# A change to a kernel

A Trainium2 kernel in raw Bass. Each change is traced through the code before it is run; then its result is given, and at the end why.

## The inputs

From the reference program:

~~~python
D_MODEL = 1024
BATCH = 1
SEQ = 1024
DEPTH = 1
GLA_HEADS = 4
GLA_DK = D_MODEL // 16
GLA_DV = D_MODEL // 8
GLA_RANK = 16
GLA_GATE_NORM = 16.0
ML_HEADS = 4
ML_DK = D_MODEL // 16
ML_DV = D_MODEL // 8
ML_CONV = 4
S5_GROUP = 16
S5_WIDTH = D_MODEL // 2
S5_GROUPS = S5_WIDTH // S5_GROUP
S5_STATE = 64
S5_DT_MIN = 0.001
S5_DT_MAX = 0.1
CHUNK = 64
FFN_HIDDEN = ((8 * D_MODEL + 767) // 768) * 256
N_BRANCH = 3
RMS_EPS = 1e-6
IN_SIZES = (
    GLA_HEADS * GLA_DK,
    GLA_HEADS * GLA_DK,
    GLA_HEADS * GLA_DV,
    GLA_RANK,
    GLA_HEADS * GLA_DV,
    ML_HEADS * ML_DK,
    ML_HEADS * ML_DK,
    ML_HEADS * ML_DV,
    ML_HEADS,
    ML_HEADS,
    ML_HEADS * ML_DV,
    S5_WIDTH,
    N_BRANCH * D_MODEL,
)
IN_DIM = sum(IN_SIZES)
DEPTH_2 = 2
MEM_LEN = 256
HEAD_DIM = 64
N_MIX_HEADS = D_MODEL // HEAD_DIM
N_MEM_HEADS = 4
N_TOK_HEADS = N_MIX_HEADS - N_MEM_HEADS
TOK_WIDTH = N_TOK_HEADS * HEAD_DIM
MEM_WIDTH = N_MEM_HEADS * HEAD_DIM
Q_LORA = 384
def setup_inputs(seed=0):
    out = dict(first_inputs(seed))
    for name, value in second_inputs(seed + 1).items():
        if name != "x":
            out[name + "_2"] = value
    return out
def setup_inputs(seed=0):
    import zlib
    import numpy as np
    out = dict(_drawn_inputs(seed))
    spreads = {}
    factors = {'ml_conv_b': 6.677,
     'ml_i_b': 7.322,
     's5_lam_re': 200.0,
     's5_glu_b': 8.0,
     'branch_gate_b': 8.0,
     'mla_q_norm_2': 8.0,
     'mla_kv_norm_2': 8.0,
     'lru_conv_b_2': 20.096,
     'lru_b_rgate_2': 64.0,
     'lru_b_igate_2': 56.961,
     'ln_g_2': 40.268,
     'ln_b_2': 21.52}
    for name, (base, spread) in spreads.items():
        noise = np.random.default_rng([zlib.crc32(name.encode()), seed]).standard_normal(out[name].shape)
        drawn = base * np.exp(spread * noise) if base else spread * noise
        out[name] = jnp.asarray(drawn.astype(out[name].dtype))
    for name, factor in factors.items():
        out[name] = (out[name] * factor).astype(out[name].dtype)
    return out
~~~

## The kernel

This version passes the check below. Parts that the changes do not touch are left out, as marked.

~~~python
import math
from contextlib import ExitStack
import numpy as np
import concourse.bass as bass
from concourse import mybir
F32 = mybir.dt.float32
F32R = mybir.dt.float32r
I32 = mybir.dt.int32
BF16 = mybir.dt.bfloat16
ACT = mybir.ActivationFunctionType
ALU = mybir.AluOpType
AX = mybir.AxisListType
P = 128
D = 1024
T = 1024
DT = D // P
HALF = 512
# ... lines 18 to 30 left out
HK = FT // 2
# ... lines 32 to 34 left out
MEM = 256
# ... lines 36 to 43 left out
    at = 0
# ... lines 45 to 56 left out
    at = 0
# ... lines 58 to 64 left out
    def __init__(self, sem, n=0):
        self.sem, self.n = sem, n
    def at(self, k):
        return self.sem, self.n + k
class Link:
    def __init__(self, eng, count):
        self.eng, self.count, self.k, self.i, self.per = eng, count, 0, None, 0
# ... lines 72 to 84 left out
class Part:
    def __init__(self, sp=None, pe=None, act=None, dve=None, pool=None):
        self.sp, self.pe, self.act, self.dve, self.pool = sp, pe, act, dve, pool
        self.left = ()
# ... lines 89 to 92 left out
        first = min(waiting, key=lambda w: w[:2])
        yield first[0]
        at = next(first[2], None)
# ... lines 96 to 104 left out
def build(nc, a):
    ctx = ExitStack()
    with ctx:
        names = {}
        spans = []
        def sb_in(scope, name, shape, dt=F32, high=False):
            names[name] = names.get(name, 0) + 1
            name = f"{name}_sb{names[name]}"
            size = -(-int(np.prod(shape[1:])) * 4 // 32) * 32
            edges = sorted(spans)
            holes = list(zip([SBUF_LO] + [e for _, e in edges], [b for b, _ in edges] + [SBUF_HI]))
            fits = [(lo, hi) for lo, hi in holes if hi - lo >= size]
            assert fits, (name, size, holes)
            at = (fits[-1][1] - size) // 32 * 32 if high else fits[0][0]
            span = (at, at + size)
            spans.append(span)
            scope.callback(spans.remove, span)
            return nc.alloc_sbuf_tensor_at(name, shape, dt, offset=at)
# ... lines 123 to 130 left out
        def split_in(scope, name, n, cols=T, high=False):
# ... lines 132 to 135 left out
        def sem_again(name):
            return spare.pop(0) if spare else sem(name)
        def over(counts):
            for count, times in counts:
                spare.append(Count(count.sem, count.n + times))
        ps = ctx.enter_context(nc.psum_tensor("ps", [P, 8, HALF], F32))
# ... lines 142 to 154 left out
        def C(name, lo=0, hi=None):
# ... lines 156 to 173 left out
        pe_s, pe_o, act_p, dve_o = sem("pe_s"), sem("pe_o"), sem("act_p"), sem("dve_o")
# ... lines 175 to 207 left out
        def linear(nm, kt, rhs, plan, emit, own=None, ntok=T, split_to=None, aside=None,
                   aside_act=None):
# ... lines 210 to 348 left out
        def token_major(chunks, cols, kt, lhs, dest, aside=None, aside_act=None):
# ... lines 350 to 415 left out
        def side_by_side(*parts):
            parts = (refill(),) + parts
            for p in parts:
                left.extend(p.left)
            with nc.Block() as block:
                @block.sync
                def _(sp):
                    together([p.sp(sp) for p in parts if p.sp])
                @block.tensor
                def _(pe):
                    together([p.pe(pe) for p in parts if p.pe])
                @block.scalar
                def _(act):
                    link = Link(act, act_own)
                    together([p.act(act, link) for p in parts if p.act])
                    link.close()
                @block.vector
                def _(dve):
                    link = Link(dve, dve_own)
                    together([p.dve(dve, link) for p in parts if p.dve])
                    link.close()
                @block.gpsimd
                def _(pool):
                    link = Link(pool, pool_own)
                    together([p.pool(pool, link) for p in parts if p.pool])
                    link.close()
# ... lines 442 to 467 left out
        PAIRS = ((4, 5), (6, 7))
# ... lines 469 to 475 left out
        def dense(at, nm, kt, rhs, plan, emit, banks, pace=1.0, store=None, jobs=None, needs=None, due=None,
# ... lines 477 to 526 left out
            def on_pe(pe):
                there = set()
# ... lines 529 to 590 left out
        def dense_tokens(at, lhs, dest, banks, pace=1.0, store=None):
            s0, base = stream["slot"], pe_done.n
            step = 3 * MM * pace
            jobs = []
# ... lines 595 to 658 left out
        def statistic(at, total, ready, banks, width, dg, st, root=True):
# ... lines 660 to 705 left out
        tokens = lambda h: slice(h * HALF, (h + 1) * HALF)
        LATE_HALVES = [(u, (0, 1)) for u in range(4)] + [(u, (h,)) for h in range(2) for u in range(4, 8)]
        EARLY_HALVES = [(u, (h,)) for h in range(2) for u in range(4)]
        def split_block(n, src, parts, mul=None, func=None):
# ... lines 710 to 746 left out
        def begin(transfers):
            with nc.Block() as block:
                @block.sync
                def _(sp):
                    for count, dst, src in transfers:
                        sp.dma_start(dst, src).then_inc(count.sem, 16)
                        count.n += 16
# ... lines 754 to 767 left out
        H = split_in(h_scope, "h", DT)
# ... lines 769 to 788 left out
        from_h = moving(H)
# ... lines 790 to 797 left out
        with ExitStack() as scope:
# ... lines 799 to 808 left out
                sem("norm1_squares"), sem("norm1_sums"), sem("norm1_scaled"), sem("norm1_biased"), sem("norm1_hi"),
# ... lines 810 to 822 left out
            S, at = [], 0.0
# ... lines 824 to 838 left out
            FOLDED = S[-1] + 3.0
# ... lines 840 to 1081 left out
            def there(k, h):
# ... lines 1083 to 1090 left out
            heads_in = dense(H0, 5, 8, from_h, ["act", "act", "dve", "dve", "act"], emit, PAIRS,
                             jobs=[(u, (h,)) for h in range(2) for u in range(4)] + [(4, (0, 1))], needs=there,
                             due={0: H0, 1: max(H0, FOLDED + 16.0)}, keep=1)
# ... lines 1094 to 1169 left out
        def gate_to_memory(at, b, outbox, banks, pace, keep=0):
            def emit(e, link, m, cols, tile, src):
                return nc.scalar.activation(tile, src, ACT.Sigmoid, bias=V("gate_b", 8 * b + m))
            part = dense(at, 8, 8, from_h, ["act"] * 8, emit, banks, pace, (outbox, lambda m: gates_out[b][:, m]),
                         keep=keep)
            gates_written[b] = part.written
            return part
        def merge_part(at, n, b, parts, scope, outbox, banks, pace=1.0, split_to=None, jobs=None, needs=None, keep=1):
# ... lines 1178 to 1191 left out
            if split_to:
                hi_s, lo_s = sem("merged_hi"), sem("merged_lo")
# ... lines 1194 to 1230 left out
        with ExitStack() as s2:
# ... lines 1232 to 1255 left out
            def scores():
# ... lines 1257 to 1312 left out
                def on_pool(pool, link):
# ... lines 1314 to 1316 left out
                    for lev in range(7):
                        for c4 in quads:
# ... lines 1319 to 1322 left out
                            for a_ in range(2):
# ... lines 1324 to 1326 left out
                                _, early = split_level(ke[:, a_, cols], lev)
# ... lines 1328 to 1330 left out
                def on_dve(dve, link):
# ... lines 1332 to 1357 left out
                    def arguments(lev):
# ... lines 1359 to 1361 left out
                        late, early = split_level(flat_cum, lev)
# ... lines 1363 to 1413 left out
        with ExitStack() as s2:
# ... lines 1415 to 1428 left out
            mean_s, root_s, diag_s, spread_t, normed_s = (sem("gla_mean"), sem("gla_root"), sem("gla_diagonal"),
# ... lines 1430 to 1578 left out
        with ExitStack() as s2:
# ... lines 1580 to 1583 left out
            gated_s, hi_s, part_s = sem("gla_gated"), sem("gla_hi"), sem("gla_lo")
# ... lines 1585 to 1589 left out
            gate = dense(0.0, 4, 8, from_h, ["act"] * 4, emit, PAIRS)
# ... lines 1591 to 1654 left out
            late = late_modulation(s2, 8.0, 4.2)
# ... lines 1656 to 1663 left out
        spilled = nc.dram_tensor("spilled_sum", (P, DT, T), F32, kind="Internal").ap()
# ... lines 1665 to 1670 left out
        with ExitStack() as scope:
# ... lines 1672 to 1689 left out
            S = sb_in(scope, "s5_state", [P, 2, 4, P])
# ... lines 1691 to 1707 left out
            def states():
# ... lines 1709 to 1716 left out
                def on_pe(pe):
                    for q in range(4):
# ... lines 1719 to 1754 left out
                        for d in range(STEPS):
                            for lo in (0, HALF):
                                first = max(lo, d * P)
# ... lines 1758 to 1971 left out
        with ExitStack() as scope:
# ... lines 1973 to 1995 left out
            hi_s, lo_s = sem_again("s5_hi"), sem_again("s5_lo")
            gated_s, hi2_s, lo2_dve, lo2_pool = (sem_again("s5_gated"), sem_again("s5_gated_hi"), sem_again("s5_gated_lo_dve"),
# ... lines 1998 to 2017 left out
            def activation():
                def on_act(act, link):
                    for h in range(2):
                        for t in range(4):
                            yield 0.1 if h == 0 else 1.0 + 0.6 * t
                            nc.scalar.activation(YP[0][:, t, tokens(h)], Y[:, h, t], ACT.Copy).then_inc(hi_s.sem, 1)
                def on_dve(dve, link):
                    for h in range(2):
                        for t in range(4):
                            yield 0.2 if h == 0 else 4.5 + 0.6 * t
                            dve.wait_ge(*hi_s.at(4 * h + t + 1))
                            nc.vector.tensor_tensor(YP[1][:, t, tokens(h)], Y[:, h, t],
                                                    YP[0][:, t, tokens(h)].bitcast(F32), ALU.subtract).then_inc(lo_s.sem, 1)
                return Part(None, None, on_act, on_dve)
            def there(k, h):
# ... lines 2033 to 2333 left out
        MP = split_in(mp_scope, "merged_parts", DT)
# ... lines 2335 to 2355 left out
        H = MP
        from_h = moving(H)
# ... lines 2358 to 2362 left out
        with ExitStack() as scope:
# ... lines 2364 to 2576 left out
            def there(k, h):
                return [(lo_pool_s if k % 2 else lo_dve_s).at((8 * h + k) // 2 + 1)]
            hidden = dense(mixed.end, 4, 8, from_h, ["act", "dve"] * 2, emit, PAIRS, jobs=EARLY_HALVES, needs=there,
                           keep=1, pauses=pauses_at(ends[1]))
# ... lines 2581 to 2591 left out
        with ExitStack() as scope:
            turned = [split_in(scope, f"ffn_t{i}", 4, HALF) for i in range(1, 5)]
            S = sb_in(scope, "ffn_weight_sums", [P, 4, 4 * P])
# ... lines 2595 to 2597 left out
            gate = sb_in(scope, "ffn_gate", [P, T])
            early = sb_in(early_scope, "ffn_hidden_early", [P, 3, HALF], high=True)
# ... lines 2600 to 2620 left out
            first = dense(0.0, 4, 8, from_h, ["act", "dve"] * 2, emit, PAIRS, keep=4)
# ... lines 2622 to 2707 left out
            def products():
# ... lines 2709 to 2797 left out
                def on_dve(dve, link):
                    tt = nc.vector.tensor_tensor
                    def sums():
                        for g in range(WINO):
# ... lines 2802 to 2812 left out
                            tt(S[:, 2], raw_of(g, 0, 0), raw_of(g, 1, 0), ALU.subtract).then_inc(sums_s.sem, 1)
                    def results():
                        for g in range(WINO):
# ... lines 2816 to 2823 left out
                            tt(gate[:, tokens(0)], bank(1), copies[:, 0], ALU.add).then_inc(pre_s.sem, 1)
# ... lines 2825 to 2827 left out
                            tt(gate[:, tokens(1)], bank(3), copies[:, 2], ALU.add).then_inc(pre_s.sem, 1)
# ... lines 2829 to 2835 left out
                            tt(out[:, tokens(1)], out[:, tokens(1)], gate[:, tokens(1)], ALU.mult).then_inc(made_s.sem, 1)
# ... lines 2837 to 2841 left out
                            tt(out[:, tokens(0)], out[:, tokens(0)], gate[:, tokens(0)], ALU.mult).then_inc(made_s.sem, 1)
# ... lines 2843 to 2873 left out
        H = tuple(sb_over(f"h2_{part}", [P, DT, T], F32R, hid_at + n * DT * T * 4) for n, part in enumerate(("hi", "lo")))
        from_h = moving(H)
        c = sb_over("latents", [P, 5, T], F32, hid_at + 2 * DT * T * 4)
        with ExitStack() as scope:
# ... lines 2878 to 2901 left out
            copied_s, added_s, turned_s = sem_again("ffn_copied"), sem_again("ffn_added"), sem_again("ffn_turned")
# ... lines 2903 to 2929 left out
            def low_weight(vec, count, j):
                vec.tensor_tensor(flat4(half_slot(w_lo, j)), weight_of(j), flat4(half_slot(w_hi, j)).bitcast(F32),
                                  ALU.subtract).then_inc(count.sem, 1)
# ... lines 2933 to 2940 left out
            def passes():
                def on_pe(pe):
                    for j, (p, k) in enumerate(steps):
# ... lines 2944 to 2948 left out
                        if k == 0:
                            if p in (2, 3, 4):
                                pe.wait_ge(*copied_s.at(4 * (p - 1)))
                            if p == 5:
                                pe.wait_ge(*added_s.at(4))
                            if p == 6:
                                pe.wait_ge(*added_s.at(8))
                                pe.wait_ge(*copied_s.at(16))
# ... lines 2957 to 2974 left out
                def on_act(act, link):
# ... lines 2976 to 3010 left out
                    def copies():
                        for p, to, h in ((0, 0, 1), (1, 4, 0), (2, 0, 0), (4, 4, 1)):
                            for m in range(4):
                                yield done_at(HK * (p + 1) - 1) + (0.1 + 0.7 * m if p < 4 else 1.2 + 1.8 * m)
                                act.wait_ge(pe_done.sem, base + HK * (p + 1))
                                nc.scalar.activation(X2[:, to + m, tokens(h)], ps[:, 4 * (p % 2) + m], ACT.Copy
                                                     ).then_inc(copied_s.sem, 1)
# ... lines 3018 to 3029 left out
                def on_dve(dve, link):
# ... lines 3031 to 3038 left out
                    def weight_sums():
                        for p in SUMMED:
                            for k in range(HK):
# ... lines 3042 to 3045 left out
                                if p == 4:
                                    used = j - 4 if k >= 4 else j - HK
                                    dve.wait_ge(*low_of(used))
# ... lines 3049 to 3074 left out
                    def results():
                        for n in range(16):
# ... lines 3077 to 3080 left out
                            dve.wait_ge(*copied_s.at((12, 8, 4, 16)[n // 4]))
# ... lines 3082 to 3139 left out
                def hidden_again(sp):
                    for n, (h, lo, hi) in enumerate(chunks):
                        yield -1.0 if n < 4 else 2.2 * (n - 3) if n < 12 else 17.6 + 3.5 * (n - 11)
                        for k in range(lo, hi):
                            count = kept_s[k % 2]
                            sp.wait_ge(count.sem, count.n - 16 * (HK - 1 - k // 2) if k > 1 else count.n)
# ... lines 3146 to 3152 left out
            def residual(h, A, ready, bank):
                cols, pace = tokens(h), (2.8, 1.7)[h]
                def on_sp(sp):
                    def fetch():
                        for t in range(8):
# ... lines 3158 to 3164 left out
                            sp.dma_start(x1r[:, n % 4], spilled[:, t, cols]).then_inc(x1_s[n % 4].sem, 16)
                    def keep():
                        for t in range(8):
                            yield A + pace * t + 3.0
                            sp.wait_ge(*res_s.at(8 * h + t + 1))
                            sp.dma_start(spilled[:, t, cols], X2[:, t, cols]).then_inc(stored.sem, 16)
# ... lines 3171 to 3213 left out
                def on_act(act, link):
                    for t in range(8):
                        yield A + pace * t + 2.2
                        act.wait_ge(*res_s.at(8 * h + t + 1))
                        nc.scalar.activation(H[0][:, t, cols], X2[:, t, cols], ACT.Copy).then_inc(hi_s.sem, 1)
                return Part(on_sp, None, on_act, on_dve, on_pool)
            parts = [passes()]
            H_AT = [e + 15.0 for e in ends]
# ... lines 3222 to 3226 left out
            def there(k, h):
# ... lines 3228 to 3231 left out
            latents = dense(ends[1], 4, 8, from_h, ["act"] * 4, emit, PAIRS, jobs=EARLY_HALVES, needs=there,
                            due=[ends[1], H_AT[1] + 13.0], keep=1)
            def kept(sp):
# ... lines 3235 to 3257 left out
        def attention(iters, U, dq, keys_n, scale, q_of, k_of, v_of, out_of, sfx, rounded, project=None, gating=None,
                      opening=None):
            causal = project is not None
# ... lines 3261 to 3273 left out
            jobs = []
# ... lines 3275 to 3309 left out
            with ExitStack() as scope:
# ... lines 3311 to 3313 left out
                rec = sb_in(scope, "att_rec" + sfx, [P, HALF])
# ... lines 3315 to 3326 left out
                with nc.Block() as block:
# ... lines 3328 to 3334 left out
                    if causal:
                        @block.sync
                        def _(sp):
# ... lines 3338 to 3341 left out
                            def to_row(u):
                                if u >= 2:
                                    sp.wait_ge(*row_in.at(16 * (u - 1)))
                                sp.wait_ge(dve_free.sem, b_e["dve"] + after["dve"][at[("R", u, 0)]])
# ... lines 3346 to 3359 left out
                        def _(pool):
# ... lines 3361 to 3369 left out
                            for kind, u in seq:
# ... lines 3371 to 3377 left out
                                if kind == "R" and u and u % 2 == 0:
                                    gating.low(pool, u // 2 - 1)
                                    pool.wait_ge(dve_o.sem, b_do + 2 * u)
# ... lines 3381 to 3386 left out
                    def _(pe):
                        def body(i):
# ... lines 3389 to 3404 left out
                            def weigh(n):
                                u, t, s = steps[n]
                                lo, hi = span(t, s)
                                g = 2 * u + t
                                pe.wait_ge(act_p.sem, val(i, len(steps), b_p + n + 1))
                                if s == 0 and (g >= 2 or i is not None):
                                    pe.wait_ge(dve_o.sem, val(i, 2 * U, b_do + g - 1))
# ... lines 3412 to 3416 left out
                            def maxima(u, b):
# ... lines 3418 to 3423 left out
                                if causal:
                                    n_keys = (b + 1) * P
                                    for lo in range(0, n_keys, HALF):
                                        hi = min(lo + HALF, n_keys)
# ... lines 3428 to 3441 left out
                                nc.tensor.matmul(pair_of(("R", u, 0))[0:CH, 0:P], mx[:, u % 2], ident, start=True,
                                                 stop=True).then_inc(pe_done.sem, 1)
                            for kind, u in seq:
# ... lines 3445 to 3461 left out
                                if kind == "S":
# ... lines 3463 to 3467 left out
                                    mine = [n for n, st in enumerate(steps) if st[0] == u]
                                    for n in mine:
                                        _, t, s = steps[n]
                                        lo, hi = span(t, s)
# ... lines 3472 to 3495 left out
                                        if causal and u + 1 < U:
                                            if 2 <= n - mine[0] < 2 + CH:
                                                maxima(u + 1, n - mine[0] - 2)
                                    if causal and u + 1 < U:
                                        to_rows(u + 1)
                                    weigh(mine[-1])
                        looped(pe, body)
                    @block.scalar
                    def _(act):
                        if causal:
# ... lines 3506 to 3515 left out
                        def body(i):
                            for kind, u in seq:
# ... lines 3518 to 3527 left out
                                if kind == "S":
                                    for n, (u2, t, s) in enumerate(steps):
                                        if u2 != u:
                                            continue
                                        lo, hi = span(t, s)
                                        act.wait_ge(pe_s.sem, val(i, len(steps), b_s + n + 1))
                                        if n >= PR or i is not None:
                                            act.wait_ge(pe_o.sem, val(i, len(steps), b_o + n - PR + 1))
                                        nc.scalar.activation(pr[n % PR][:, 0:hi - lo], ps[:, 4 + n % 2, 0:hi - lo],
                                                             ACT.Exp, scale=scale).then_inc(act_p.sem, 1)
                                        if causal and u + 1 < U and n == step_at[(u, 0, 1)]:
                                            take_part(i, "V", u + 1)
                                        if causal and n == step_at[(u, 1, 0)] and 0 < u < U - 1:
                                            round_slot(act, i, s0 + u + 1 + RING, U)
                                        if causal and u % 2 == 0 and n == step_at[(u, 1, 4)]:
                                            gating.high(act, u // 2)
                        if not causal:
                            together([refilled.act(act, None)])
                        looped(act, body)
                    dve_links = U * ((2 if causal else 0) + 2)
                    @block.vector
                    def _(dve):
                        link = Link(dve, dve_own)
                        if causal:
                            opening.constants(dve)
                        def take_maxima(i, u, b):
                            j = at[("A", u, b)]
                            dve.wait_ge(pe_done.sem, val(i, J, base + j + 1))
                            if causal:
# ... lines 3557 to 3563 left out
                        def normalise(i, u, t, between=()):
                            mine = slice(64 * (u % 2), 64 * (u % 2) + 64)
                            other = slice(64 - 64 * (u % 2), 128 - 64 * (u % 2))
                            dve.wait_ge(pe_o.sem, val(i, len(steps), b_o + step_at[(u, t, last(t))] + 1))
                            for b in between:
                                n = HALF // len(between)
                                cols = slice((b - between[0]) * n, (b - between[0] + 1) * n)
                                ins = nc.vector.reciprocal(rec[mine, cols], ps[other, 6 + t, cols])
                                if b < between[-1]:
                                    take_maxima(i, u + 1, b)
                            if not between:
                                ins = nc.vector.reciprocal(rec[mine], ps[other, 6 + t])
                            link(ins)
                            nc.vector.tensor_tensor(out_of(i, u)[:, HALF * t:HALF * (t + 1)], ps[mine, 6 + t],
                                                    rec[mine], ALU.mult).then_inc(dve_o.sem, 1)
                            dve.wait_ge(dve_o.sem, val(i, 2 * U, b_do + 2 * u + t + 1))
                        def body(i):
                            late = None
                            if i is not None:
                                link.loop(i, dve_links)
                            for kind, u in seq:
                                if kind == "P":
# ... lines 3586 to 3589 left out
                                    for t in range(2):
                                        link(nc.vector.tensor_tensor(rec[64:96], pair[j % 2][96:128, tokens(t)],
                                                                     rot[96:128, tokens(t)], ALU.mult))
                                        link(nc.vector.tensor_tensor(q_[:, tokens(t)], q_[:, tokens(t)], rec[64:96],
# ... lines 3594 to 3596 left out
                                if kind == "A":
                                    for b in range(CH if causal else 2):
                                        take_maxima(i, u, b)
                                if kind == "R":
                                    j = at[("R", u, 0)]
                                    dve.wait_ge(pe_done.sem, val(i, J, base + j + 1))
                                    if causal:
# ... lines 3604 to 3609 left out
                                                                ALU.mult).then_inc(dve_free.sem, 1)
                                if kind == "S":
                                    if causal and u + 1 < U:
                                        for b in range(2):
                                            take_maxima(i, u + 1, b)
                                        normalise(i, u, 0, range(2, 6))
                                        for b in range(5, CH):
                                            take_maxima(i, u + 1, b)
# ... lines 3618 to 3624 stand in the diff
                        if iters > 1:
                            assert link.k == dve_links
                        dve_own.n += link.k * iters
            pe_done.n += J * iters
            act_free.n += after["act"][-1] * iters
            dve_free.n += after["dve"][-1] * iters
            pe_s.n += len(steps) * iters
            pe_o.n += len(steps) * iters
            act_p.n += len(steps) * iters
            dve_o.n += 2 * U * iters
            if causal:
                stream["slot"] += U * iters
                over([(row_s, 16 * U), (row_in, 16 * U), (low_s, 2 * U)])
        def closing_norm(layer, z_parts, x, x_loaded, needs, kept, split, scope):
# ... lines 3639 to 3643 left out
            rest_mean = sb_in(scope, "ln_rest_mean", [P, 2, HALF])
# ... lines 3645 to 3649 left out
            narrow_s, moment_s, mdiag_s, var_s, root_s, rdiag_s, mean_s, inverse_s, copied_s, cen_dve_s, cen_pool_s = (
# ... lines 3651 to 3660 left out
            out = dense(0.0, 8, 8, moving(z_parts), ["dve"] * 8, emit, PAIRS, jobs=LATE_HALVES, needs=needs)
# ... lines 3662 to 3724 left out
            def moments(h, A):
                cols = tokens(h)
                chunks = HALF // P
                def on_pe(pe):
# ... lines 3729 to 3739 left out
                    nc.tensor.matmul(ps[:, h], ones, dg[:, h, 0].rearrange("p c j -> p (c j)"), start=True, stop=True
                                     ).then_inc(mean_s.sem, 1)
# ... lines 3742 to 3748 left out
                def on_dve(dve, link):
# ... lines 3750 to 3755 left out
                    link(nc.vector.tensor_tensor(st[:, h, 2], st[:, h, 0], st[:, h, 0], ALU.mult))
                    nc.vector.scalar_tensor_tensor(st[:, h, 2], st[:, h, 1], EPS, st[:, h, 2], ALU.add, ALU.subtract
                                                   ).then_inc(var_s.sem, 1)
                    yield A + 4.0
                    dve.wait_ge(*root_s.at(h + 1))
                    link(nc.vector.reciprocal(st[:, h, 3], st[:, h, 3]))
                    diagonal(1, st[:, h, 3]).then_inc(rdiag_s.sem, 1)
# ... lines 3763 to 3770 stand in the diff
                    nc.scalar.activation(st[:, h, 3], st[:, h, 2], ACT.Sqrt).then_inc(root_s.sem, 1)
                    yield A + 4.3
                    act.wait_ge(*mean_s.at(h + 1))
                    nc.scalar.activation(rest_mean[:, h], ps[:, h], ACT.Copy).then_inc(copied_s.sem, 1)
                def on_pool(pool, link):
                    for t in range(4, 8):
                        yield A + 5.2 + 1.3 * (t - 4)
                        if t == 4:
                            pool.wait_ge(*copied_s.at(h + 1))
                        nc.gpsimd.tensor_tensor(x[:, t, cols], x[:, t, cols], rest_mean[:, h], ALU.subtract
                                                ).then_inc(cen_pool_s.sem, 1)
                return Part(None, on_pe, on_act, on_dve, on_pool)
            def normed(h, A, ready, bank):
                cols = tokens(h)
                def on_sp(sp):
                    for t in range(8):
                        yield A + 1.3 * t + 3.0
                        sp.wait_ge(*biased_s.at(8 * h + t + 1))
                        sp.dma_start(kept[:, t, cols], x[:, t, cols]).then_inc(stored.sem, 16)
                def on_dve(dve, link):
                    for t in range(10):
                        yield A + 1.3 * t
                        n = 8 * h + t
                        if t < 8:
                            if t == 0:
                                dve.wait_ge(*ready)
                            dve.wait_ge(*(cen_dve_s.at(4 * h + t + 1) if t < 4 else cen_pool_s.at(4 * h + t - 3)))
# ... lines 3798 to 3825 left out
            ready_at = [end + 3.2 + 8.0 for end in ends]
            for h in range(2):
                parts += [moments(h, ends[h] + 3.2), normed(h, ready_at[h], inverse_s.at(h + 1), 2 + h)]
            there = lambda k, h: [(lo_pool_s if k % 2 else lo_dve_s).at((8 * h + k) // 2 + 1)]
            stored.n += 16 * 16
            used = [(acc_s, 3), (shift_s, 1), (pre_s, 8), (sq_s, 16), (acc2_s, 14), (sum_s, 6), (scaled_s, 16), (biased_s, 16),
                    (narrow_s, 2), (moment_s, 2), (mdiag_s, 2), (var_s, 2), (root_s, 2), (rdiag_s, 2), (mean_s, 2),
# ... lines 3833 to 3852 stand in the diff
        posi = sb_in(rope_scope, "rope_pos", [P, T], I32)
        posi_at = spans[-1][0]
        begin([(loaded, posi[up], a["pos"])])
        g_scope = ctx.enter_context(ExitStack())
        z_scope = ctx.enter_context(ExitStack())
        closing_out = nc.dram_tensor("closing_gate", (P, DT, T), F32, kind="Internal").ap()
        mem_z_out = nc.dram_tensor("mem_heads", (P, 2, T), F32, kind="Internal").ap()
        mem_rows_out = nc.dram_tensor("mem_maxima", (MEM_HEADS * CH, P), F32, kind="Internal").ap()
        mem_z_s = sem_again("mem_heads_written")
        with ExitStack() as scope:
# ... lines 3863 to 3896 left out
            with ExitStack() as s2:
# ... lines 3898 to 3911 left out
                sq_s, acc_s, app_s, hi_s, lo_s, roped = (sem_again("latent_squares"), sem_again("latent_sums"),
# ... lines 3913 to 3926 left out
                first = dense(0.0, 4, 8, from_h, ["act", "dve", "act", "act"], emit, PAIRS)
                def emit(e, link, m, cols, tile, src):
                    return nc.scalar.activation(tile, src, ACT.Silu)
                closing = dense(first.end, 8, 8, from_h, ["act"] * 8, emit, (6, 7), 1.33,
                                (outbox, lambda m: closing_out[:, m]), keep=1)
                def latent_norm(at, tiles, weight, banks, spread):
                    n = len(tiles)
                    def on_act(act, link):
                        for t in tiles:
                            yield at + 1.6 * (t - tiles[0])
                            if t == 4:
                                act.wait_ge(act_free.sem, first.freed[0])
# ... lines 3939 to 3946 left out
                    def on_dve(dve, link):
# ... lines 3948 to 3953 left out
                        for t in tiles:
# ... lines 3955 to 3957 left out
                            if t >= 2:
                                dve.wait_ge(*lo_s.at(t - 1))
                            nc.vector.scalar_tensor_tensor(tmp[t % 2][:], c[:, t], V(weight, t - tiles[0]),
                                                           pair[banks[0] // 2], ALU.mult, ALU.mult).then_inc(app_s.sem, 1)
                    def on_pool(pool, link):
                        for t in tiles:
                            yield at + 18.5 + 3.0 * (t - tiles[0])
                            pool.wait_ge(*hi_s.at(t + 1))
                            nc.gpsimd.tensor_tensor(c_lo[:, t], tmp[t % 2][:], c_hi[:, t].bitcast(F32), ALU.subtract
                                                    ).then_inc(lo_s.sem, 1)
# ... lines 3968 to 3979 left out
                rec = sb_over("mem_rec", [P, HALF], F32, ang_at + 8 * MEM)
# ... lines 3981 to 3988 left out
                def memory_heads(A, S, pace, ready):
# ... lines 3990 to 4063 left out
                    def on_dve(dve, link):
# ... lines 4065 to 4074 left out
                        for u in range(MEM_HEADS):
                            mine = slice(64 * (u % 2), 64 * (u % 2) + 64)
                            other = slice(64 - 64 * (u % 2), 128 - 64 * (u % 2))
                            for t in range(2):
# ... lines 4079 to 4081 left out
                                nc.vector.tensor_tensor(qm[0:64, u, tokens(t)], ps[mine, 4 + t], rec[mine], ALU.mult
# ... lines 4083 to 4085 left out
                free_now = [lo_s.at(5), app_s.at(5), mean.done, (act_free.sem, first.freed[3]), (dve_free.sem, first.freed[1])]
                side_by_side(first, closing, Part(None, None, rope_sines, rope), *parts,
                             memory_heads(64.0, 86.0, 4.1, free_now))
                mem_z_s.n += 64
                emptied = [(count.sem, count.n) for count in outbox.sems] + [(mem_z_s.sem, mem_z_s.n)]
                over([(sq_s, 5), (acc_s, 3), (app_s, 5), (hi_s, 5), (lo_s, 5), (km_s, 16), (vm_s, 16), (qk_s, 4), (max_s, 9),
# ... lines 4092 to 4096 left out
                Z = sb_in(z_scope, "z", [P, DT, T], high=True)
                z_at = spans[-1][0]
            cqs, ckvs = ((c_hi[:, lo:hi], c_lo[:, lo:hi]) for lo, hi in ((0, 3), (3, 5)))
            g = sb_in(g_scope, "gate2", [P, DT, T], high=True)
            g_at = spans[-1][0]
            H = sb_over("z0_hi", [P, DT, T], F32R, g_at), sb_over("z0_lo", [P, DT, T], F32R, z_at)
# ... lines 4103 to 4112 left out
            class Opening:
                done = constants_s
                def loads(self, sp):
                    self.emptied(sp)
                    sp.dma_start(g[:], closing_out).then_inc(g_s.sem, 16)
                    sp.dma_start(Z[:, 6:8], mem_z_out).then_inc(g_s.sem, 16)
# ... lines 4119 to 4133 left out
            def project(pe, i, u, pair_of, s0):
# ... lines 4135 to 4138 left out
                for part, parts, first, kt in (("Q", cqs, 0, 3), ("K", ckvs, 3, 2)):
                    o = pair_of((part, u, 0))
                    for k in range(kt):
                        mm = three(tile(first + k), [moving(parts)(0, k, h) for h in range(2)],
# ... lines 4143 to 4169 left out
            gated_s, hi_s, lo_s = sem_again("z0_gated"), sem_again("z0_hi"), sem_again("z0_lo")
            class Gating:
                order = [6, 7, 0, 1, 2, 3, 4]
                def one(self, pool, m):
                    nc.gpsimd.tensor_tensor(Z[:, m], Z[:, m], g[:, m], ALU.mult).then_inc(gated_s.sem, 1)
                def first(self, pool):
# ... lines 4176 to 4182 left out
                def high(self, act, step):
                    for n, m in self.tiles(step):
                        act.wait_ge(*gated_s.at(n + 1))
                        nc.scalar.activation(H[0][:, m], Z[:, m], ACT.Copy).then_inc(hi_s.sem, 1)
                def low(self, pool, step):
                    for n, m in self.tiles(step):
                        pool.wait_ge(*hi_s.at(n + 1))
                        nc.gpsimd.tensor_tensor(H[1][:, m], Z[:, m], H[0][:, m].bitcast(F32), ALU.subtract
                                                ).then_inc(lo_s.sem, 1)
            attention(1, TOK_HEADS, QK, T, QK ** -0.5, lambda u: qh[:, u % 2], lambda u: kh[:, u % 2],
                      lambda u, s: vh[:, u % 2, s],
                      lambda i, u: Z[64 * (u % 2):64 * (u % 2) + 64, u // 2],
                      "_t", lambda u: (qr[:, u % 2], kr[:, u % 2]), project=project, gating=Gating(),
                      opening=Opening())
            over([(constants_s, 1), (keys_s, 2)])
        lru_scope = ctx.enter_context(ExitStack())
        pairs_scope = ctx.enter_context(ExitStack())
        g_mem = sb_in(lru_scope, "lru_closing_mem", [P, 2, T], high=True)
        qm_pairs = sb_in(pairs_scope, "lru_qm_pairs", [P, 2, T], high=True)
        pairs_at = spans[-1][0]
# ... lines 4203 to 4224 stand in the diff
            z_at = spans[-1][0]
            z_hi = sb_in(z_scope, "z_hi", [P, DT, T], F32R)
            zhi_at = spans[-1][0]
            z_lo = sb_over("z_lo", [P, DT, T], F32R, z_at)
            r, ig = (sb_over(name, [P, 2, T], F32, zhi_at + n * 2 * T * 4) for n, name in enumerate(("lru_r", "lru_i")))
            gw = sb_over("lru_gate_w", [P, 2 * SLOT, P], F32, zhi_at + 4 * T * 4)
            gr = sb_over("lru_closing", [P, 2, T], F32, zhi_at + 6 * T * 4)
# ... lines 4232 to 4241 left out
            gated_s, hi_s, lo_s = sem_again("lru_gated"), sem_again("lru_z_hi"), sem_again("lru_z_lo")
# ... lines 4243 to 4246 left out
            inputs = dense(0.0, 6, 8, from_h, ["act"] * 6, emit, PAIRS)
# ... lines 4248 to 4251 left out
            def emit(e, link, m, cols, tile, src):
                if m >= 2:
                    link.eng.wait_ge(*gated_s.at(m - 1))
                return nc.scalar.activation(gr[:, m % 2], src, ACT.Silu)
            closing = dense(C0, 6, 8, from_h, ["act"] * 6, emit, PAIRS, 1.34, keep=1)
            closing_in = closing.freed
            def recurrence():
# ... lines 4259 to 4277 left out
                def on_act(act, link):
# ... lines 4279 to 4282 left out
                    for t in range(6):
# ... lines 4284 to 4293 left out
                        nc.scalar.activation(Z[:, t], r[:, t % 2], ACT.Tanh).then_inc(tanh_s.sem, 1)
# ... lines 4295 to 4298 left out
                        nc.scalar.activation(Z[:, t], Z[:, t], ACT.Sqrt, scale=-1.0).then_inc(sqrt_s.sem, 1)
# ... lines 4300 to 4304 left out
                def on_dve(dve, link):
# ... lines 4306 to 4337 left out
                    def share():
                        for t in range(6):
# ... lines 4340 to 4343 left out
                            nc.vector.scalar_tensor_tensor(Z[:, t], xc[:, t % 2], 1.0, Z[:, t], ALU.add, ALU.mult
# ... lines 4345 to 4354 left out
            def gating():
                at = [closing.job_end[(m, (0, 1))] for m in range(6)]
                def gated(dve):
                    for m in range(6):
# ... lines 4359 to 4361 left out
                        nc.vector.tensor_tensor(Z[:, m], Z[:, m], gr[:, m % 2], ALU.mult).then_inc(gated_s.sem, 1)
                def rest(dve):
                    for m in range(3):
                        yield max(at[m] + 5.0, R_END + 1.5 + 0.3 * m)
                        dve.wait_ge(*hi_s.at(m + 1))
                        nc.vector.tensor_tensor(z_lo[:, m], Z[:, m], z_hi[:, m].bitcast(F32), ALU.subtract
                                                ).then_inc(lo_s.sem, 1)
                def on_act(act, link):
                    for m in range(3):
# ... lines 4371 to 4374 left out
                        act.wait_ge(*gated_s.at(m + 1))
                        nc.scalar.activation(z_hi[:, m], Z[:, m], ACT.Copy).then_inc(hi_s.sem, 1)
# ... lines 4377 to 4380 left out
            rec = sb_over("lru_mem_rec", [P, HALF], F32, raw_at + 8 * T)
# ... lines 4382 to 4406 left out
            def memory_heads(A, S, pace):
# ... lines 4408 to 4515 left out
                def heads(dve, link):
# ... lines 4517 to 4530 left out
                    for u in range(MEM_HEADS):
                        mine, other = half_of(u), half_of(u + 1)
# ... lines 4533 to 4549 left out
            X3 = sb_in(scope, "x3", [P, DT, T], high=True)
            x3_parts = ((0, 1), (1, 2), (2, 4), (4, 8))
            x3_s = [sem_again(f"x3_loaded{n}") for n in range(4)]
            def load_x3(sp):
                yield -5.0
                for count, (lo, hi) in zip(x3_s, x3_parts):
                    sp.dma_start(X3[:, lo:hi], spilled[:, lo:hi]).then_inc(count.sem, 16)
            parts, *_ = closing_norm(1, (z_hi, z_lo), X3, {lo: count.at(16) for count, (lo, hi) in zip(x3_s, x3_parts)},
                                     lambda k, h: [lo_s.at(k + 1)] if k >= 3 else [], a["out"], None, scope)
            def kept(sp):
# ... lines 4560 to 4562 left out
            def last_tiles():
                def on_dve(dve, link):
                    yield -4.0
                    nc.vector.tensor_tensor(qm_pairs[:, 1], qm_pairs[:, 1], g_mem[:, 1], ALU.mult).then_inc(gated_s.sem, 1)
                    for m in range(3, 8):
                        yield -3.0 + 0.1 * m
                        dve.wait_ge(*hi_s.at(m + 1))
                        nc.vector.tensor_tensor(z_lo[:, m], made(m), z_hi[:, m].bitcast(F32), ALU.subtract
                                                ).then_inc(lo_s.sem, 1)
                def on_act(act, link):
                    for m in range(3, 8):
                        yield -4.0 + 0.1 * m
                        if m == 7:
                            act.wait_ge(*gated_s.at(7))
# ... lines 4577 to 4594 left out
    both = lambda x, y: [h for two in zip(x, y) for h in two]
    none = [[np.zeros((P, P), np.float32)] * 4]
    halves = a00 + none + both(a10, a11) + a00 + a01 + both(a00, a10) + a01 + a11
    tiles = [t for h in halves for t in h]
# ... lines 4599 to 4614 left out
    at, parts = 0, []
# ... lines 4616 to 4661 left out
        at, n = VEC[name]
# ... lines 4663 to 4683 left out
        at, n = CONST[name]
# ... lines 4685 to 4711 left out
        tiles = np.stack(tiles).reshape(-1, SLOT, P, P)
# ... lines 4713 to 4740 left out
~~~

## The check

Each version is built for the chip and then run in the instruction-level simulator with its race detector on. The run must end, and the outputs must be finite and agree with the reference within bounds. A version can fail by a data race, a semaphore race, a deadlock, NaN or inf, wrong values, a read of memory that it has not written, or a refusal by the build. The simulator fills memory that was never written with NaN and refuses most reads of bytes that still belong to an earlier tile.

## Change 1, to the kernel above

~~~diff
--- before.py
+++ after.py
@@ -3618,7 +3618,7 @@
                                     else:
                                         normalise(i, u, 0)
                                     late = u
-                                if late is not None and (kind == "R" or (kind == "S" and u == U - 1)):
+                                if late is not None and (kind == "R" or (kind == "S" and u == U - 1 and not causal)):
                                     normalise(i, late, 1)
                                     late = None
                         looped(dve, body)
@@ -3763,8 +3763,8 @@
                     for t in range(4):
                         yield A + 4.9 + 0.7 * t
                         if t == 0:
-                            dve.wait_ge(*copied_s.at(h + 1))
-                        nc.vector.tensor_tensor(x[:, t, cols], x[:, t, cols], rest_mean[:, h], ALU.subtract).then_inc(cen_dve_s.sem, 1)
+                            dve.wait_ge(*mean_s.at(h + 1))
+                        nc.vector.tensor_tensor(x[:, t, cols], x[:, t, cols], ps[:, h], ALU.subtract).then_inc(cen_dve_s.sem, 1)
                 def on_act(act, link):
                     yield A + 3.0
                     act.wait_ge(*var_s.at(h + 1))
@@ -3833,20 +3833,28 @@
                     (inverse_s, 2), (copied_s, 2), (cen_dve_s, 8), (cen_pool_s, 8)]
             return parts, ready_at, there, used + ([(hi_s, 16), (lo_dve_s, 8), (lo_pool_s, 8)] if split else
                                                    [(hi_s, 0), (lo_dve_s, 0), (lo_pool_s, 0)])
-        def last_products(tiles, z, g, hi, lo, gated_s, hi_s, lo_s, first):
+        def last_tile(z, g, hi, lo, rec, gated_s, hi_s, lo_s, first):
+            mine, other, h1 = slice(64, 128), slice(0, 64), tokens(1)
+            def gate(h):
+                return nc.vector.tensor_tensor(z[:, tokens(h)], z[:, tokens(h)], g[:, tokens(h)], ALU.mult
+                                               ).then_inc(gated_s.sem, 1)
             def on_dve(dve, link):
-                for n, m in enumerate(tiles):
-                    yield -4.0 + 2.0 * n
-                    nc.vector.tensor_tensor(z[:, m], z[:, m], g(m), ALU.mult).then_inc(gated_s.sem, 1)
-                for n, m in enumerate(tiles):
-                    yield -1.0 + 1.0 * n
-                    dve.wait_ge(*hi_s.at(first + n + 1))
-                    nc.vector.tensor_tensor(lo[:, m], z[:, m], hi[:, m].bitcast(F32), ALU.subtract).then_inc(lo_s.sem, 1)
+                yield -8.0
+                gate(0)
+                link(nc.vector.reciprocal(rec[mine], ps[other, 7]))
+                nc.vector.tensor_tensor(z[mine, h1], ps[mine, 7], rec[mine], ALU.mult).then_inc(dve_o.sem, 1)
+                dve.wait_ge(dve_o.sem, dve_o.n)
+                gate(1)
+                for h in range(2):
+                    yield -3.0 + h
+                    dve.wait_ge(*hi_s.at(first + h + 1))
+                    nc.vector.tensor_tensor(lo[:, tokens(h)], z[:, tokens(h)], hi[:, tokens(h)].bitcast(F32), ALU.subtract
+                                            ).then_inc(lo_s.sem, 1)
             def on_act(act, link):
-                for n, m in enumerate(tiles):
-                    yield -2.5 + 2.0 * n
-                    act.wait_ge(*gated_s.at(first + n + 1))
-                    nc.scalar.activation(hi[:, m], z[:, m], ACT.Copy).then_inc(hi_s.sem, 1)
+                for h in range(2):
+                    yield -7.0 + 3.5 * h
+                    act.wait_ge(*gated_s.at(first + h + 1))
+                    nc.scalar.activation(hi[:, tokens(h)], z[:, tokens(h)], ACT.Copy).then_inc(hi_s.sem, 1)
             return Part(None, None, on_act, on_dve)
         up = slice(64, 128)
         rope_scope = ctx.enter_context(ExitStack())
@@ -4203,22 +4211,29 @@
         from_h = moving(H)
         with ExitStack() as scope:
             X3 = sb_in(scope, "x3", [P, DT, T])
-            x3_s = sem_again("x3_loaded")
-            begin([(x3_s, X3[:], spilled)])
+            x3_parts = ((0, 1), (1, 2), (2, 4), (4, 8))
+            x3_s = [sem_again(f"x3_loaded{n}") for n in range(4)]
+            def load_x3(sp):
+                yield -8.0
+                for count, (lo, hi) in zip(x3_s, x3_parts):
+                    sp.dma_start(X3[:, lo:hi], spilled[:, lo:hi]).then_inc(count.sem, 16)
             parts, ready_at, there, used = closing_norm(
-                0, H, X3, {0: (x3_s.sem, x3_s.n)}, lambda k, h: [lo_s.at(8)] if k == 5 else [], spilled, H, scope)
+                0, H, X3, {lo: count.at(16) for count, (lo, hi) in zip(x3_s, x3_parts)},
+                lambda k, h: [lo_s.at(8 + h)] if k == 5 else [], spilled, H, scope)
+            last_rec = sb_in(scope, "att_last_rec", [P, HALF])
             def emit(e, link, m, cols, tile, src):
                 if m < 2:
                     return nc.scalar.activation(qm_pairs[:, m, cols], src, ACT.Copy)
                 return nc.scalar.activation(g_mem[:, m - 2, cols], src, ACT.Silu)
-            early = dense(ready_at[0] + 6.0, 4, 8, from_h, ["act"] * 4, emit, PAIRS, jobs=EARLY_HALVES, needs=there,
-                          due=[at + 6.0 for at in ready_at], keep=1)
+            out_end = ready_at[1] - 11.2
+            early = dense(out_end + 0.3, 4, 8, from_h, ["act"] * 4, emit, PAIRS, jobs=EARLY_HALVES, needs=there,
+                          due=[out_end + 0.3, out_end + 22.0], keep=1)
             def kept(sp):
                 yield early.end
                 sp.wait_ge(stored.sem, stored.n)
-            side_by_side(last_products((5,), Z, lambda m: g[:, m], H[0], H[1], gated_s, hi_s, lo_s, 7), *parts, early,
-                         Part(kept))
-            over(used + [(gated_s, 8), (hi_s, 8), (lo_s, 8)])
+            side_by_side(Part(load_x3), last_tile(Z[:, 5], g[:, 5], H[0][:, 5], H[1][:, 5], last_rec, gated_s, hi_s, lo_s, 7),
+                         *parts, early, Part(kept))
+            over(used + [(gated_s, 9), (hi_s, 9), (lo_s, 9)] + [(x, 16) for x in x3_s])
         z0_scope, z_scope = z_scope, ctx.enter_context(ExitStack())
         with ExitStack() as scope:
             Z = sb_in(z_scope, "z", [P, DT, T])
~~~

### Trace

1. The diff, hunk by hunk.
 - Attention DVE loop: the last `normalise(i, late, 1)` is no longer issued when `causal`. It touches PSUM bank 7, `rec`, `Z[64:128, 5]`, `pe_o` and `dve_o`.
 - `moments.on_dve`: tiles 0..3 wait on `mean_s` and read `ps[:, h]`. Before, they waited on `copied_s` and read `rest_mean[:, h]`.
 - `last_products` becomes `last_tile`: two halves, a reciprocal from bank 7, a multiply, and `gated_s`, `hi_s`, `lo_s` at 8 and 9.
 - `begin` for X3 becomes four DMAs on four semaphores inside the large block. `last_rec` is new, 2048 bytes per partition. The `k == 5` need is `lo_s.at(8 + h)`, `early` starts sooner, and `over` counts 9.

2. Does the moved normalisation name the same bytes? The causal call has U = TOK_HEADS = 16 - 4 = 12, so the last u is 11. In `normalise`, u % 2 = 1 gives mine = 64:128 and other = 0:64; t = 1 gives bank 6 + 1 = 7 and columns 512:1024 of `Z[64:128, 5]`. `last_tile` has `mine, other, h1 = slice(64, 128), slice(0, 64), tokens(1)`, bank 7 and z = `Z[:, 5]`. These agree.

3. Does the `dve_o` count still close? Attention now performs 2*12 - 1 = 23 increments, while `dve_o.n += 2 * U * iters` adds 24. `last_tile` makes the 24th and then waits on `dve_o.n`, exactly the 24th. Attention waits below that: pool waits `b_do + 2 * u` with even u, at most 20, and `weigh` waits `g - 1`, at most 22 for g = 23. No wait is stranded. `link.k` drops by one, and `dve_own.n += link.k * iters` follows it. The assertion on `dve_links` runs only for iters > 1.

4. Does the final PE product in bank 7 precede the new reciprocal? The removed call carried `dve.wait_ge(pe_o.sem, ...)`, and `last_tile` has no such wait. The two sit in different `nc.Block()` bodies. Code in this kernel also carries compute results across blocks without a fresh wait, such as the tiles of H read with `[]` as needs. Synchronisation at a block's end is not printed, so this remains a small uncertainty rather than a finding.

5. Can the next dense overwrite bank 7 early? `closing_norm` runs `dense(0.0, 8, 8, ..., PAIRS, jobs=LATE_HALVES, needs=needs)`. Job 0 has halves (0, 1), and its k = 5 needs `lo_s.at(8)` and `lo_s.at(9)`. The ninth `lo_s` follows the bank 7 read on DVE. If job 0 takes (4, 5) and job 1 takes (6, 7) in order, PE writes bank 7 only after that wait. The slot selection is left out; nothing printed contradicts this.

6. `last_tile` by hand, with first = 7. `gate(0)` takes `gated_s` to 8. `link` encloses the reciprocal before its result is multiplied, the `dve_o` wait orders the multiply before `gate(1)`, and that gate takes `gated_s` to 9. ACT waits 8 then 9 and raises `hi_s` to 8 then 9. DVE waits those and raises `lo_s` to 8 then 9. H[0] shares bytes with g, and H[1] with Z. The ACT write of hi half 0 follows gate 0's read; gate 1 reads the other half. Each lo half replaces the same Z elements after ACT has read them. No cycle arises, since the first gate waits on nothing from ACT. `over` with 9 matches.

7. New operands: the reciprocal and multiply read one PSUM tensor and write SBUF on VectorE. The multiply has only one SBUF input, `rec[mine]`. These are legal forms, already used in `normalise`. `last_rec` is written on 64:128 before it is read there.

8. X3: parts (0,1), (1,2), (2,4), (4,8) cover eight tiles. Each semaphore gets 16, each wait is `count.at(16)`, and `over` adds 16 for each. A later store to `spilled[:, t]` follows the use of X3 tile t, which follows its load. The full SBUF total cannot be formed, and the added area is small.

9. Could moving `early` forward block PE before h = 1 statistics? `ready_at[1]` is ends[1] + 3.2 + 8.0, so subtracting 11.2 gives ends[1]. Normed half 0 is traced on DVE from ends[0] + 11.2 in steps of 1.3, while `moments(1)` begins from ends[1] + 3.2. The half 0 parts therefore tend to precede the half 1 waits. The exact dense scheduling is left out; no cycle is shown.

10. Now the mean in PSUM. PE writes `ps[:, h]` and increments `mean_s`. ACT then does `act.wait_ge(*mean_s.at(h + 1))` and `nc.scalar.activation(rest_mean[:, h], ps[:, h], ACT.Copy).then_inc(copied_s.sem, 1)`. Before the change DVE waited for `copied_s` and read SBUF. After it, DVE waits for the same `mean_s.at(h + 1)` and four times subtracts `ps[:, h]`. Is anything else between the two readers? The yields 4.3 and 4.9 only place instructions within each engine's own order; they are not waits. `copied_s` is now awaited only by pool. For h = 0, both engines are released at mean 1 and read bank 0 on partitions 0..127; for h = 1 they do so at mean 2 in bank 1.

11. Are two readers harmless? The Trainium skill's "PSUM — Partial Sum Buffer" states that ScalarE and VectorE reading one bank and quadrant together raise `PSUM_COLLISION`, read against read included, and that colliding reads mostly return wrong data. The 512-column copy and the first 512-column subtraction share all four quadrants. The other DVE dependencies at this point, such as `root_s`, precede the copy and cannot order it.

12. Weighing: the moved normalisation, counts and tile halves close on their lines, with the block boundary and hidden bank selection as residual doubts. The unordered ACT and DVE reads of `ps[:, h]` lost their only ordering, `copied_s`, and occur on both halves in both closing norms. The uncertainty is whether the detector reports reader against reader; since a bank conflict counts as a race, the forecast is a race found at this mean bank.

Verdict before the run: it fails with a data race (chance of passing: 37 in 100).

### Result

The version failed with a data race.

~~~text
PsumBankConflict: PSUM bank conflict (core 0): DVE READ(ps) and the earlier Activation READ(ps) both use PSUM bank 0, partitions 0-31, and nothing orders them: the earlier instruction is Activation instruction #1198 and engine DVE is only synchronized with Activation instructions through #1197.
Prior Instruction I-21720 : ACT Activation wait:S[norm1_squares]>=49 out=[dt.float32@ln_rest_mean_sb1_20937_set:[[1024, 128], [1, 512]]] in=[dt.float32@ps_set:[[4096, 128], [1, 512]], 0, 1, 0] func=ActivationFunctionType.Copy  update:S[norm1_scaled]++1
Current Instruction I-21941 : DVE TensorTensor wait:S[norm1_squares]>=49 out=[dt.float32@x3_sb1_20931_set:[[8192, 128], [1, 512]]] in=[dt.float32@x3_sb1_20931_set:[[8192, 128], [1, 512]], dt.float32@ps_set:[[4096, 128], [1, 512]]] op=AluOpType.subtract  update:S[norm1_biased]++1
~~~

## Trying a fix

Steps 10 to 12 found it. Activation #1198 is the `ACT.Copy` of `ps[:, h]` into `rest_mean`; I-21941 is the DVE subtraction. Both wait for `norm1_squares` >= 49, the renamed `mean_s`, so bank 0 has two unordered readers. The copy's own increment must release DVE.

~~~diff
--- before.py
+++ after.py
@@ -3764,5 +3764,5 @@
                         yield A + 4.9 + 0.7 * t
                         if t == 0:
-                            dve.wait_ge(*mean_s.at(h + 1))
+                            dve.wait_ge(*copied_s.at(h + 1))
                         nc.vector.tensor_tensor(x[:, t, cols], x[:, t, cols], ps[:, h], ALU.subtract).then_inc(cen_dve_s.sem, 1)
                 def on_act(act, link):
~~~

The copy raises `copied_s` on completion, after its own wait on `mean_s`, so all four subtractions follow both the PE write and the ACT read, in both halves and both norms. DVE still takes the mean from PSUM. No count or space changes, and the wait stood there before the change. What remains open is a left-out later use of banks 0 and 1, and the untested remainder of the change, above all the moved `early` dense and the four X3 semaphores. Chance of passing: 80 in 100.

The patched version passed the check.

The run confirms that ordering the two readers is enough for the check; the patched version was not run on a chip. It cures the fault. It gives up DVE's start beside the ACT copy but keeps the PSUM operand. "must release DVE" is too strong: the copy could instead wait for `cen_dve_s`, holding back pool. The rest of the change passed only together, with no hunk proven alone.

## Why change 1 failed

The rule is that two engines' accesses to one PSUM bank and quadrant need an order between them even when both only read. It comes from the message and from the Trainium skill's PSUM page. Before the change DVE waited for `copied_s` and read `rest_mean` in SBUF, so it neither touched the bank nor ran ahead of the copy. A chip would be harmed too when the two reads overlap, which the shared release makes likely; not run on a chip.

The trace in hindsight. The forecast was right, and by the real cause: steps 10 and 11 decided it, and both hold. Steps 1 and 9 say that `early` starts sooner, which the printed code does not show: its start went from `ready_at[0] + 6.0`, that is ends[0] + 17.2, to ends[1] + 0.3. That is sooner only if the two ends lie less than 16.9 apart, and they are not printed. The second `due` became later, from ends[1] + 17.2 to ends[1] + 22.0. The doubt in step 12, whether reader against reader is reported, is settled by the message. Step 4 left the bank 7 read without its `pe_o` wait, resting on an unprinted block boundary; step 5 rested on left-out bank selection and step 9 on left-out dense scheduling. The patched version keeps all three places and passes in the simulator, which says nothing of a chip.

To carry over. When a change lets a second engine read a PSUM bank directly instead of an SBUF copy, check that its read is ordered against the copying engine's read and not merely after the matmul; two reads of one bank and quadrant must be ordered as well.
